# A change to a kernel

A Trainium2 kernel in raw Bass. Each change is traced through the code before it is run; then its result is given, and at the end why.

## The inputs

From the reference program:

~~~python
D_MODEL = 1024
BATCH = 1
SEQ = 512
DEPTH = 2
N_EVEN = (DEPTH + 1) // 2
N_ODD = DEPTH // 2
A_HEADS = 8
A_HEAD_DIM = 64
IDX_HEADS = 4
IDX_DIM = 64
TOPK_MAX = 256
Q_BLOCK = 128
B_HEADS = 4
B_DK = 64
B_DV = 128
GLA_RANK = 16
GLA_TAU = 16.0
GLA_CHUNK = 64
C_WIDTH = D_MODEL
CONV_WIDTH = 31
REL_BUCKETS = 32
REL_MAX_EXACT = 16
REL_MAX_DIST = 128
EPS = 1e-6
A_W = A_HEADS * A_HEAD_DIM
B_KW = B_HEADS * B_DK
B_VW = B_HEADS * B_DV
EVEN_SPLIT = [A_W, A_W, A_W, A_W,
              IDX_HEADS * IDX_DIM, IDX_DIM, IDX_HEADS,
              B_KW, B_KW, B_VW, B_VW, GLA_RANK]
EVEN_COLS = int(sum(EVEN_SPLIT))
ODD_SPLIT = [C_WIDTH, C_WIDTH, C_WIDTH]
ODD_COLS = int(sum(ODD_SPLIT))
MIX_W = A_W + B_VW
kernel_name = "hybrid_dsa_gla_conformer_block"
_drawn_inputs = setup_inputs
def setup_inputs(seed: int = 0) -> dict:
    key = jax.random.key(seed)
    ks = jax.random.split(key, 20)
    f32 = jnp.float32
    nrm = lambda k, shape, s: jax.random.normal(k, shape, f32) * s
    return {
        "x": nrm(ks[0], (BATCH, SEQ, D_MODEL), 1.0),
        "rel_bias": nrm(ks[1], (REL_BUCKETS, A_HEADS), 0.5),
        "norm_even": 1.0 + nrm(ks[2], (N_EVEN, D_MODEL), 0.02),
        "w_in_even": nrm(ks[3], (N_EVEN, D_MODEL, EVEN_COLS), D_MODEL ** -0.5),
        "w_gla_lr": nrm(ks[4], (N_EVEN, GLA_RANK, B_KW), GLA_RANK ** -0.5),
        "b_gla_lr": nrm(ks[5], (N_EVEN, B_KW), 0.1),
        "gla_norm": 1.0 + nrm(ks[6], (N_EVEN, B_DV), 0.02),
        "w_out_even": nrm(ks[7], (N_EVEN, MIX_W, D_MODEL), MIX_W ** -0.5),
        "norm_odd": 1.0 + nrm(ks[8], (N_ODD, D_MODEL), 0.02),
        "w_in_odd": nrm(ks[9], (N_ODD, D_MODEL, ODD_COLS), D_MODEL ** -0.5),
        "conv_w": nrm(ks[10], (N_ODD, CONV_WIDTH, C_WIDTH), CONV_WIDTH ** -0.5),
        "conv_b": nrm(ks[11], (N_ODD, C_WIDTH), 0.02),
        "conv_ln_g": 1.0 + nrm(ks[12], (N_ODD, C_WIDTH), 0.02),
        "conv_ln_b": nrm(ks[13], (N_ODD, C_WIDTH), 0.02),
        "w_out_odd": nrm(ks[14], (N_ODD, C_WIDTH, D_MODEL), C_WIDTH ** -0.5),
        "norm_f": 1.0 + nrm(ks[15], (D_MODEL,), 0.02),
    }
def setup_inputs(seed=0):
    import zlib
    import numpy as np
    out = dict(_drawn_inputs(seed))
    spreads = {}
    factors = {'norm_even': 2.949,
     'b_gla_lr': 2.97,
     'gla_norm': 6.568,
     'norm_odd': 6.336,
     'conv_b': 4.409,
     'conv_ln_g': 7.643,
     'conv_ln_b': 8.0,
     'norm_f': 2.864}
    for name, (base, spread) in spreads.items():
        noise = np.random.default_rng([zlib.crc32(name.encode()), seed]).standard_normal(out[name].shape)
        drawn = base * np.exp(spread * noise) if base else spread * noise
        out[name] = __import__('jax').numpy.asarray(drawn.astype(out[name].dtype))
    for name, factor in factors.items():
        out[name] = (out[name] * factor).astype(out[name].dtype)
    return out
~~~

## The kernel

This version passes the check below. Parts that the changes do not touch are left out, as marked.

~~~python
from contextlib import ExitStack
import concourse.bass as bass
from concourse import mybir
F32 = mybir.dt.float32
F32R = mybir.dt.float32r
BF16 = mybir.dt.bfloat16
I32 = mybir.dt.int32
U8 = mybir.dt.uint8
ALU = mybir.AluOpType
ACT = mybir.ActivationFunctionType
AX = mybir.AxisListType
P = 128
D = 1024
S = 512
KC = D // P
TB = S // P
HALF = S // 2
EPS = 1e-6
AH, AD = 8, 64
IH, ID = 4, 64
BH, DK, DV = 4, 64, 128
RANK = 16
TAU = 16.0
# ... lines 24 to 32 stand in the diff
C_QA, C_KA, C_VA, C_GA = 0, 512, 1024, 1536
C_QI = 2048
C_KI = C_QI + IH * ID
C_WI = C_KI + ID
C_QB = C_WI + IH
C_KB = C_QB + BH * DK
C_VB = C_KB + BH * DK
C_GB = C_VB + BH * DV
C_LR = C_GB + BH * DV
M_KI = ID + RANK + IH
B_FIRST = (4, 5, 6, 7, 0, 1, 2, 3)
def bucket_starts():
    import math
    first = {}
    for d in range(S):
# ... lines 48 to 51 left out
        first.setdefault(b, d)
    return [first[b] for b in range(NB)]
# ... lines 54 to 69 left out
def hybrid_trunk(nc, x, rel_bias, norm_even, w_in_even, w_gla_lr, b_gla_lr, gla_norm, w_out_even,
                 norm_odd, w_in_odd, conv_w, conv_b, conv_ln_g, conv_ln_b, w_out_odd, norm_f, out):
    SLOTS = plan_slots()
    NS = len(SLOTS)
    WSRC = {"e": w_in_even[0], "oe": w_out_even[0], "o": w_in_odd[0], "oo": w_out_odd[0]}
    S_VB, S_QA, S_KA, S_VA, S_GB, S_GA, S_OE, S_ODD, S_OO = 4, 6, 8, 10, 12, 14, 16, 20, 32
    FIRST, evac_by = {}, []
    CHUNK, GATE = {}, {}
    for j, (kind, ks, pieces) in enumerate(SLOTS):
        if kind == "a":
            FIRST[j] = len(evac_by)
            if S_ODD <= j < S_OO:
# ... lines 82 to 93 left out
    def evacs_through(g, who):
        return sum(1 for e in evac_by[:g + 1] if e == who)
# ... lines 96 to 101 left out
    with ctx:
        def sb(name, shape, dt=F32):
            return ctx.enter_context(nc.sbuf_tensor(name, shape, dt))
        def sem(name):
            return ctx.enter_context(nc.semaphore(name))
# ... lines 107 to 109 left out
        hT_hi = sb("hT_hi", [P, KC, S], F32R)
        hT_lo = sb("hT_lo", [P, KC, S], F32R)
        r_x = sb("r_x", [P, 4096])
# ... lines 113 to 124 stand in the diff
        ones = sb("ones", [P, P])
        level_mask = sb("level_mask", [P, 6, P], U8)
        NROW = CW + 4
        pvec = sb("pvec", [P, KC, NROW])
# ... lines 129 to 134 left out
        w_lr = sb("w_lr", [M_KI, BH * DK])
        lwT = sb("lwT", [M_KI, S])
# ... lines 137 to 144 left out
        neg_max = sb("neg_max", [P, TB * AH])
        row_sum = sb("row_sum", [P, TB * AH])
# ... lines 147 to 158 stand in the diff
        kbT = r_qkb[:, 1024:2048]
        gate_a = r_qkb[:].rearrange("p (t d) -> p t d", t=TB)
# ... lines 161 to 163 left out
        relu_b = [r_ka[:, 512 * i:512 * i + 512] for i in range(4)]
        score = {tb: r_va[:, o:o + P * (tb + 1)] for tb, o in ((1, 0), (2, 256), (3, 640))}
        MASK_AT = (0, 128, 384, 768)
        bsum = r_ob[:, 0:1024]
# ... lines 168 to 174 stand in the diff
        iota_p = r_vb[:, 128:256].bitcast(I32)
        ixor = r_vb[:, 256:384].bitcast(I32)
        ixor_up = r_vb[:, 384:512].bitcast(I32)
        ishift = r_vb[:, 512:640].bitcast(I32)
        bias_by_dist = r_vb[0:AH, 1024:1664]
# ... lines 180 to 184 left out
        sq_b = [r_att[:, 512 * i:512 * i + 512] for i in range(TB)]
        conv_y = lambda c: (r_oa if c < 4 else r_ob)[:, 512 * (c % 4):512 * (c % 4) + 512]
        PADW = S + CW - 1
        NPAD = 6
        upad = [(r_va if i < 3 else r_qkb)[:, 576 * (i % 3):576 * (i % 3) + PADW] for i in range(NPAD)]
        sgl = [r_vb[:, 512 * i:512 * i + 512] for i in (0, 1)]
# ... lines 191 to 198 stand in the diff
        sq_junk = r_att[:, D:2 * D]
        AT_REL = KC * NROW + 4
        ROW_NO, ROW_CB, ROW_LG, ROW_LB = CW, CW + 1, CW + 2, CW + 3
        def bias_cols(h, w):
            last = bias_tab[:, h, w - 1:w]
            return bass.AP(last.tensor, last.offset, [list(last.ap[0]), [-1, w]])
# ... lines 205 to 208 left out
        bias_rows = nc.dram_tensor("bias_rows", [AH, S + P], F32, kind="Internal").ap()
        bank = [ctx.enter_context(nc.psum_tensor(f"bank{i}", [P, 512], F32)) for i in range(8)]
# ... lines 211 to 231 left out
        half_squares = sem("half_squares")
# ... lines 233 to 236 left out
        pvec_ready = sem("pvec_ready")
# ... lines 238 to 271 left out
        att_zero = sem("att_zero")
# ... lines 273 to 282 left out
        u_ready = sem("u_ready")
# ... lines 284 to 291 left out
        lnvar_ready = sem("lnvar_ready")
        lnrstd_ready = sem("lnrstd_ready")
# ... lines 294 to 299 stand in the diff
        tap_step = sem("tap_step")
        mixed_b = sem("mixed_b")
# ... lines 302 to 314 left out
        level = lambda lv: [(lv, h) for h in range(BH)]
        FILLS = ["k0", "k1", "kv0", "kv1", "kv2"] + sum((level(lv) for lv in [0] + LEVELS), []) + OB_FILLS
# ... lines 317 to 320 left out
        LAST_FILL = {"k": FILL_NO["k1"], **{lv: FILL_NO[(lv, BH - 1)] for lv in LEVELS}}
        NSTEP = TB * AH
        ATT_S0 = S_GB
        def wait_slot_used(eng, j):
# ... lines 325 to 328 left out
            else:
                eng.wait_ge(half_used, sum(1 for i in range(0, j + 1, 2) if SLOTS[i][0] == "b"))
        def proj_bank(g):
            return bank[g % 4 + (4 if g >= FIRST[S_ODD] else 0)]
        def odd_bank(half, c):
            b = (4 + (FIRST[S_ODD] + c // 2) % 4) if half == 0 else c // 2
# ... lines 335 to 337 left out
            return bank[b][:, HALF * (c % 2):HALF * (c % 2) + HALF]
        def mixed_bank(n):
# ... lines 340 to 345 stand in the diff
            x_rows = x[0].rearrange("(t p) d -> t p d", p=P)
            for t in (0, 1):
                sp.dma_start(x_t[:, t, :], x_rows[t]).then_inc(x_in[t], 16)
            sp.dma_start(even_rows[:], norm_even.rearrange("a (c p) -> (a c) p", p=P)).then_inc(even_in, 16)
            raw_0 = w_raw[0][:].rearrange("p (k n) -> p k n", k=KC)
            src_0 = WSRC["e"].rearrange("(k p) n -> p k n", p=P)[:, :, C_QI:C_QI + 2 * P]
            sp.dma_start(raw_0[:, 0:4, :], src_0[:, 0:4, :]).then_inc(first_raw, 16)
            sp.dma_start(raw_0[:, 4:KC, :], src_0[:, 4:KC, :]).then_inc(raw_in[0], 16)
            for t in (2, 3):
                sp.dma_start(x_t[:, t, :], x_rows[t]).then_inc(x_in[t], 16)
            def load(j):
                kind, ks, pieces = SLOTS[j]
                if j >= 2:
                    sp.wait_ge(lo_ready, j - 1)
                for at, m, c0, n in pieces:
# ... lines 361 to 366 left out
                    sp.dma_start(dst, src).then_inc(raw_in[j % 2], 16)
            load(1)
            sp.dma_start(param_rows[0:CW, :], conv_w[0]).then_inc(params_in, 16)
            for r, v in ((ROW_NO, norm_odd), (ROW_CB, conv_b), (ROW_LG, conv_ln_g), (ROW_LB, conv_ln_b)):
                sp.dma_start(param_rows[r:r + 1, :], v).then_inc(params_in, 16)
            sp.dma_start(small_rows[0:2, :], b_gla_lr[0].rearrange("(a n) -> a n", a=2)).then_inc(params_in, 16)
            sp.dma_start(small_rows[2:3, :], gla_norm).then_inc(params_in, 16)
            sp.dma_start(w_lr[ID + IH:M_KI, :], w_gla_lr[0]).then_inc(params_in, 16)
            sp.dma_start(rel_in_rows[:], rel_bias).then_inc(params_in, 16)
            load(2)
            for j in range(3, NS):
                if j == 4:
                    sp.wait_ge(ki_ready, 1)
                    sp.dma_start(kiT[ID:2 * ID, :], kiT[0:ID, :]).then_inc(ki_twice, 16)
                if j == 5:
                    sp.wait_ge(rev_ready, 1)
                    sp.dma_start(bias_rows, bias_by_dist).then_inc(bias_stored, 16)
                if j in TABLE_HEADS:
                    sp.wait_ge(bias_stored, 16)
                    sp.wait_ge(normed, 2 * TB)
                    h0, h1 = TABLE_HEADS[j]
                    rows = bias_rows[h0:h1, 1:1 + S]
                    src = bass.AP(rows.tensor, rows.offset, [[1, P], [S + P, h1 - h0], [1, S]])
                    sp.dma_start(bias_tab[:, h0:h1, :], src).then_inc(table_in, 16)
# ... lines 391 to 398 stand in the diff
            for t in range(TB):
                for half in range(2):
                    cols = slice(512 * half, 512 * half + 512)
                    sp.wait_ge((y_left, y_right)[half], t + 1)
                    sp.dma_start(out_rows[t][:, cols], x_t[:, t, cols]).then_inc(out_done, 16)
            sp.wait_ge(out_done, 16 * 2 * TB)
        @block.gpsimd
        def _(pool):
            chain = [0]
            def link(ins):
                chain[0] += 1
                ins.then_inc(pool_chain, 1)
                pool.wait_ge(pool_chain, chain[0])
# ... lines 412 to 414 left out
            link(nc.gpsimd.memset(ident[:], 0.0))
            link(affine(ident[:], ident[:], ALU.not_equal, 1.0, -1, 1))
            nc.gpsimd.memset(ones[:], 1.0).then_inc(pool_const, 1)
            link(nc.gpsimd.memset(minus_half[:], -0.5))
# ... lines 419 to 421 left out
            link(nc.gpsimd.memset(neg_mask[:, 0:P], 0.0))
# ... lines 423 to 427 left out
            def rsqrt(first, last, ready, value, done):
                pool.wait_ge(ready, value)
                nc.gpsimd.tensor_tensor(rstd[:, first:last], stat[:, first:last], minus_half[:, first:last],
# ... lines 431 to 441 left out
            def quarter_lo(j, i):
                cols = slice(512 * i, 512 * i + 512)
# ... lines 444 to 480 left out
            def diff(it):
# ... lines 482 to 486 left out
                if it == "k":
                    dv = dst.rearrange("p (b c) -> p b c", c=P)
                    bv = bsum.rearrange("p (b c) -> p b c", c=P)
                    last = bv[:, :, P - 1:P].to_broadcast([P, 8, P])
                    nc.gpsimd.tensor_tensor(dv, last, bv, ALU.subtract).then_inc(diff_ready, 2)
# ... lines 492 to 498 left out
            def add_products(c):
                for k in range(1, POOL_TAPS):
                    n, m = POOL_TAPS * c + k, (POOL_TAPS - 1) * c + k - 1
# ... lines 502 to 505 left out
            for s_ in range(NS):
# ... lines 507 to 516 left out
                if s_ == S_ODD - 1:
# ... lines 518 to 527 left out
                elif s_ + 2 < NS and s_ != 2:
# ... lines 529 to 532 left out
                        diag = score[tb][:, P * tb:P * tb + P]
                        affine(diag, diag, ALU.is_ge, HIDDEN, -1, 1).then_inc(causal_ready, 1)
                    split_lo(s_ + 2)
# ... lines 536 to 542 stand in the diff
                    rsqrt(0, 16, ob_var, 1, ob_rstd)
                if s_ in JOB:
                    add_products(JOB[s_])
# ... lines 546 to 548 left out
        def _(act):
            chain = [0]
            def link(ins):
                chain[0] += 1
                ins.then_inc(act_chain, 1)
                act.wait_ge(act_chain, chain[0])
            def split_hi(j):
# ... lines 556 to 562 left out
                nc.scalar.activation(v(w_hi[j % 3]), v(w_raw[j % 2]), ACT.Copy).then_inc(hi_ready, 1)
            def hT_high(base, order, bank_of, scale):
                for n, c in enumerate(order):
                    act.wait_ge(hT_in_bank, base + n + 1)
                    nc.scalar.activation(hT_hi[:, c, :], bank[bank_of(n)][:], ACT.Copy,
                                         scale=scale(c)).then_inc(hT_hi_ready, 1)
            def half_high(base, half, half_bank, scale, chunks=range(KC)):
                for c in chunks:
                    act.wait_ge(hT_in_bank, base + KC * half + c - c % 2 + 2)
                    nc.scalar.activation(hT_hi[:, c, HALF * half:HALF * half + HALF], half_bank(half, c), ACT.Copy,
                                         scale=scale(c)).then_inc(hT_hi_ready, 1)
            def empty(g, dst, rows=P, scale=1.0, func=ACT.Copy):
                act.wait_ge(group_done, g + 1)
                nc.scalar.activation(dst, proj_bank(g)[0:rows, :], func, scale=scale).then_inc(act_emptied, 1)
# ... lines 577 to 583 left out
            nc.scalar.activation(w_hi[0][:, 0:1024], w_raw[0][:, 0:1024], ACT.Copy).then_inc(first_hi, 1)
# ... lines 585 to 587 left out
            nc.scalar.activation(w_hi[0][:, 1024:2048], w_raw[0][:, 1024:2048], ACT.Copy).then_inc(second_hi, 1)
# ... lines 589 to 591 left out
            for t in (2, 3):
                act.wait_ge(rstd_ready, t + 1)
                nc.scalar.activation(oa[:, t, :], x_t[:, t, 0:512], ACT.Copy, scale=rstd[:, t:t + 1]).then_inc(normed, 1)
                nc.scalar.activation(ob[:, t, :], x_t[:, t, 512:], ACT.Copy, scale=rstd[:, t:t + 1]).then_inc(normed, 1)
            half_high(0, 1, even_bank, even_row)
            split_hi(1)
            def exps(it):
                n = ITEM_NO[it]
                act.wait_ge(diff_ready, 2 * (n + 1))
                nc.scalar.activation(lin[n % 4], lin[n % 4], ACT.Exp, scale=1.0 / TAU).then_inc(exp_ready, 1)
# ... lines 602 to 608 left out
            for s_ in range(S_OE):
# ... lines 610 to 615 left out
                elif s_ == 1:
                    act.wait_ge(group_done, g + 1)
                    nc.scalar.activation(kiT[0:ID, :], proj_bank(g)[0:ID, :], ACT.Copy).then_inc(ki_ready, 1)
                    nc.scalar.activation(lwT[ID:M_KI, :], proj_bank(g)[ID:M_KI, :], ACT.Copy).then_inc(act_emptied, 1)
                elif s_ == 2:
                    empty(g, qbT[:, 0:S], scale=DK ** -0.5)
                    act.wait_ge(wi_T, 1)
                    nc.scalar.activation(wi[:], bank[6][:, 0:TB * (RANK + IH)].rearrange(
                        "p (t c) -> p t c", t=TB)[:, :, 0:IH], ACT.Copy,
                        scale=ID ** -0.5 * IH ** -0.5).then_inc(wi_ready, 1)
# ... lines 626 to 636 left out
                    empty(g + 1, qbT[:, S:], scale=DK ** -0.5)
                    act.wait_ge(z_added, 2)
                    link(nc.scalar.activation(lin[1], lin[0], ACT.Abs))
                    link(nc.scalar.activation(lin[1], lin[1], ACT.Exp, scale=-1.0))
                    nc.scalar.activation(lin[1], lin[1], ACT.Ln, bias=1.0).then_inc(softplus, 1)
                elif s_ == 3:
                    empty(g, kbT[:, 0:S])
                    empty(g + 1, kbT[:, S:])
                    act.wait_ge(bsum_ready, 1)
                    nc.scalar.activation(q_dec, bsum, ACT.Exp, scale=1.0 / TAU).then_inc(exp_ready, 1)
# ... lines 647 to 650 left out
                        empty(g + t, vb[:, t, :])
                    exps("k")
# ... lines 653 to 658 stand in the diff
                    sc = AD ** -0.5 if s_ < S_KA else 1.0
                    empty(g, dst[:, c, :], scale=sc)
                    if its:
                        exps(its[0])
                    empty(g + 1, dst[:, c + 1, :], scale=sc)
# ... lines 664 to 674 left out
                elif s_ >= ATT_S0:
# ... lines 676 to 686 left out
                    if s_ == S_GB + 1:
                        act.wait_ge(act_emptied, evacs_through(FIRST[S_GB] + 3, "act"))
                        nc.scalar.activation(r_vb[:], r_vb[:], ACT.Silu).then_inc(gates_silu, 1)
# ... lines 690 to 694 left out
            def row_squares(base, n0, half, squared=lambda t: None, rows=range(TB)):
                for t in rows:
                    act.wait_ge(dve_emptied, base + TB * half + t + 1)
                    n = TB * half + t
                    if n0 + n:
                        act.wait_ge(half_squares, n0 + n)
                    nc.scalar.activation(sq_junk[:, 0:512], x_t[:, t, 512 * half:512 * half + 512], ACT.Square,
                                         accum_out=half_sq[:, n:n + 1]).then_inc(half_squares, 1)
                    squared(t)
            odd_row = lambda c: pvec[:, c, ROW_NO:ROW_NO + 1]
            for s_ in range(S_OE, S_ODD):
                split_hi(s_ + 2)
                if s_ == S_ODD - 2:
                    row_squares(0, 0, 0)
            row_squares(0, 0, 1, rows=range(TB - 1))
            act.wait_ge(group_done, FIRST[S_ODD - 1] + 2)
            half_high(R_ODD, 0, odd_bank, odd_row)
            row_squares(0, 0, 1, rows=(TB - 1,))
            wait_slot_used(act, S_ODD - 1)
            half_high(R_ODD, 1, odd_bank, odd_row)
            def products(c):
                if c >= 4:
                    act.wait_ge(conv_done, c - 3)
                act.wait_ge(u_ready, c + 1)
                for k in range(POOL_TAPS):
                    tap, m = PE_TAPS + k, (POOL_TAPS - 1) * c + k - 1
                    src, w = upad[c % NPAD][:, tap:tap + S], pvec[:, c, tap:tap + 1]
                    if k == 0:
                        ins = nc.scalar.activation(pool_acc[c % 4], src, ACT.Identity, scale=w,
                                                   bias=pvec[:, c, ROW_CB:ROW_CB + 1])
                    else:
                        if m >= 4:
                            act.wait_ge(pool_added, m - 3)
                        ins = nc.scalar.activation(prod[m % 4], src, ACT.Copy, scale=w)
# ... lines 729 to 733 left out
            for s_ in range(S_ODD, S_OO):
                split_hi(s_ + 2)
# ... lines 736 to 746 stand in the diff
                    nc.scalar.activation(sgl[c % 2], proj_bank(g + 1)[:], ACT.Sigmoid).then_inc(act_emptied, 1)
                    if s_ in JOB:
                        products(JOB[s_])
                else:
# ... lines 751 to 756 stand in the diff
                    if s_ < S_OO - 1:
                        empty(g + 1, gate_s(c + 1), func=ACT.Silu)
            def norm_silu(c):
# ... lines 760 to 762 left out
                nc.scalar.activation(m_bank(c)[:], conv_y(c), ACT.Silu, scale=pvec[:, c, ROW_LG:ROW_LG + 1],
                                     bias=pvec[:, c, ROW_LB:ROW_LB + 1]).then_inc(ln_silu, 1)
            def m_high(c):
                act.wait_ge(m_ready, c + 1)
                nc.scalar.activation(hT_hi[:, c, :], m_bank(c)[:], ACT.Copy).then_inc(hT_hi_ready, 1)
# ... lines 768 to 779 left out
            for s_ in range(S_OO, NS - 2):
                split_hi(s_ + 2)
            def final_left(t):
                act.wait_ge(rstd_ready, 2 * TB + t + 1)
                act.wait_ge(weighted, t + 1)
                nc.scalar.activation(x_t[:, t, 0:512], x_weighted[:, t, 0:512], ACT.Copy,
                                     scale=rstd[:, t:t + 1]).then_inc(y_left, 1)
# ... lines 787 to 790 left out
        def _(dve):
            chain = [0]
            def link(ins):
                chain[0] += 1
                ins.then_inc(dve_chain, 1)
                dve.wait_ge(dve_chain, chain[0])
# ... lines 797 to 802 left out
            def row_variance(t, n0, half):
                dve.wait_ge(half_squares, n0 + TB * half + t + 1)
                v = stat[:, t:t + 1]
                if half == 0:
                    link(nc.vector.tensor_scalar(v, half_sq[:, t:t + 1], 1.0 / D, EPS, ALU.mult, ALU.add))
# ... lines 808 to 810 left out
            def hT_low(base, order, bank_of, scale):
                for n, c in enumerate(order):
                    dve.wait_ge(hT_hi_ready, base + n + 1)
                    nc.vector.scalar_tensor_tensor(
                        out=hT_lo[:, c, :], in0=bank[bank_of(n)][:], scalar=scale(c),
                        in1=hT_hi[:, c, :].bitcast(F32), op0=ALU.mult, op1=ALU.subtract).then_inc(hT_ready, 1)
            def half_low(base, half, half_bank, scale, chunks=range(KC)):
                for c in chunks:
                    dve.wait_ge(hT_hi_ready, base + KC * half + c - c % 2 + 2)
                    cols = slice(HALF * half, HALF * half + HALF)
                    nc.vector.scalar_tensor_tensor(
                        out=hT_lo[:, c, cols], in0=half_bank(half, c), scalar=scale(c),
# ... lines 823 to 838 left out
            nc.vector.tensor_tensor_reduce(out=junk[2], in0=x_t[:, 2, :], in1=x_t[:, 2, :], scale=1.0 / D, scalar=EPS,
# ... lines 840 to 849 left out
            nc.vector.tensor_copy(level_mask[:, 5, :], ident[:]).then_inc(masks_ready, 1)
            dve.wait_ge(params_T, 1)
            nc.vector.tensor_copy(pvec[:], bank[7][:, 0:KC * NROW].rearrange(
                "p (c r) -> p c r", c=KC)).then_inc(pvec_ready, 1)
            nc.vector.tensor_copy(pb3[:, 0:3], bank[7][:, KC * NROW:KC * NROW + 3]).then_inc(pvec_ready, 1)
            nc.vector.tensor_copy(rel_rows[:], bank[7][0:AH, AT_REL:AT_REL + NB]).then_inc(pvec_ready, 1)
            dve.wait_ge(pvec_ready, 3)
            starts = bucket_starts() + [S]
            for b in range(NB):
                lo_d, hi_d = starts[b], starts[b + 1]
                last = nc.vector.tensor_copy(bias_by_dist[:, P + lo_d:P + hi_d],
# ... lines 861 to 925 left out
            def empty_fill(f):
# ... lines 927 to 935 left out
                if isinstance(f, tuple):
                    lv, h = f
                    a = attn[:, TB * h:TB * h + TB, :]
                    dve.wait_ge(att_zero, 1)
# ... lines 940 to 1011 left out
            for n in range(NSTEP):
# ... lines 1013 to 1021 left out
                if n < TB:
                    dve.wait_ge(ob_squared, n + 1)
                    nc.vector.tensor_reduce(stat[:, 4 * n:4 * n + 4], sq_b[n].rearrange("p (h e) -> p h e", h=BH),
# ... lines 1025 to 1032 left out
                if n in range(10, 10 + TB):
                    t = n - 10
                    dve.wait_ge(ob_rstd, 1)
                    heads = ob[:, t, :].rearrange("p (h e) -> p h e", h=BH)
                    link(nc.vector.tensor_tensor(heads, heads, rstd[:, BH * t:BH * t + BH].unsqueeze(2).to_broadcast(
                        [P, BH, DV]), ALU.mult))
# ... lines 1039 to 1069 left out
            odd_row = lambda c: pvec[:, c, ROW_NO:ROW_NO + 1]
# ... lines 1071 to 1092 left out
            for i in range(NPAD):
                ins = nc.vector.memset(upad[i][:, 0:CW - 1], 0.0)
            link(ins)
            chunk_slots = sorted(CHUNK, key=lambda j: CHUNK[j])
            def glu(c):
                g = FIRST[chunk_slots[c]]
# ... lines 1099 to 1109 stand in the diff
                acc, k = bank[c % 3][:], taps[c][i]
                u, w = upad[c % NPAD][:, k:k + S], pvec[:, c, k:k + 1]
                if i:
# ... lines 1113 to 1121 stand in the diff
                ins.then_inc(tap_step, 1)
                count[0] += 1
                tap_no[c, i] = count[0]
            def finish_conv(c):
                dve.wait_ge(tap_step, tap_no[c, len(taps[c]) - 1])
                dve.wait_ge(pool_added, (POOL_TAPS - 1) * (c + 1))
                nc.vector.tensor_tensor(conv_y(c), bank[c % 3][:], pool_acc[c % 4], ALU.add).then_inc(conv_done, 1)
            def pairs(c, n, a, glus={}):
                for i in range(n):
                    if i in glus:
                        glu(glus[i])
                    if c < KC:
# ... lines 1134 to 1141 stand in the diff
            glu(1)
# ... lines 1143 to 1153 stand in the diff
                                               op0=ALU.mult, op1=ALU.add).then_inc(centred, 1)
            dve.wait_ge(lnsq_paired, 2)
# ... lines 1156 to 1188 left out
            def weigh(t, half):
                cols = slice(512 * half, 512 * half + 512)
# ... lines 1191 to 1200 left out
        def _(pe):
            pe.wait_ge(pool_chain, 2)
            def transpose_blocks(order, blocks, ready, bank_of):
                for n, t in blocks:
                    ready(n, t)
                    ins = nc.tensor.transpose(bank[bank_of(n)][:, P * t:P * t + P], hx(t, order[n]), ident[:])
# ... lines 1207 to 1213 left out
            def even_rows_in(t):
# ... lines 1215 to 1218 left out
                for c in range(KC):
                    pe.wait_ge(normed, 2 * t + (1 if c < 4 else 2))
                    ins = nc.tensor.transpose(even_bank(half, c)[:, P * (t % 2):P * (t % 2) + P], hx(t, c), ident[:])
                    if t % 2:
                        ins.then_inc(hT_in_bank, 1)
            def params_transposed():
                pe.wait_ge(params_in, 16 * 9)
                for c in range(KC):
                    nc.tensor.transpose(bank[7][:, NROW * c:NROW * c + NROW], param_rows[0:NROW, P * c:P * c + P],
                                        ident[0:NROW, 0:NROW])
                nc.tensor.transpose(bank[7][:, KC * NROW:KC * NROW + 3], small_rows[:], ident[0:3, 0:3])
                nc.tensor.transpose(bank[7][0:AH, AT_REL:AT_REL + NB], rel_in_rows[:],
                                    ident[0:NB, 0:NB]).then_inc(params_T, 1)
# ... lines 1232 to 1234 left out
            nc.tensor.transpose(bank[2][:, 0:KC], even_rows[:], ident[0:KC, 0:KC]).then_inc(even_T, 1)
# ... lines 1236 to 1238 left out
            def bank_free(g):
# ... lines 1240 to 1242 left out
                if FIRST[S_ODD] <= g < FIRST[S_ODD] + 4:
                    pe.wait_ge(hT_ready, R_ODD + 2 * (g - FIRST[S_ODD]) + 2)
# ... lines 1245 to 1247 left out
                elif evac_by[g - 4] == "val":
                    pe.wait_ge(u_ready, evacs_through(g - 4, "val"))
# ... lines 1250 to 1270 left out
            def unit_b(j, t, part=(0, 4), hT_base=None):
                g = FIRST[j] + t
                ks = SLOTS[j][1]
                first, final = j % 2 == 0, j % 2 == 1
# ... lines 1275 to 1278 left out
                for i in range(*part):
                    k = ks[i]
                    if hT_base is not None:
                        pe.wait_ge(hT_ready, hT_base + (i if first else 4 + i) + 1)
# ... lines 1283 to 1328 left out
            pe.wait_ge(pvec_ready, 3)
# ... lines 1330 to 1401 left out
            def outputs_b(t):
                n = FILL_NO[f"ob{t}0"]
                pe.wait_ge(fill_emptied, FILL_NO[(1, BH - 1)] + 1)
# ... lines 1405 to 1424 left out
            def qk_pair(n):
# ... lines 1426 to 1432 left out
                for c0, c1 in ((0, w // 2), (w // 2, w)):
                    for i in range(2):
                        ins = nc.tensor.matmul(bank[4 + i][:, c0:c1],
                                               qaT[64 * i:64 * i + 64, h // 2, P * tb:P * tb + P],
                                               kaT[64 * i:64 * i + 64, h // 2, c0:c1], start=True, stop=True)
                        if c1 == w:
                            ins.then_inc(qk_done, 1)
            def prob_transpose(n):
# ... lines 1441 to 1444 left out
                for i in range(tb + 1):
                    ins = nc.tensor.transpose(bank[6][:, P * i:P * i + P], prob[n % 2][:, P * i:P * i + P], ident[:])
# ... lines 1447 to 1462 left out
            for s_ in range(3, S_OE):
                slot_ready(s_)
                if SLOTS[s_][0] == "a":
                    for half in range(2):
                        group_a(s_, half, between=among(FILL_IN.get((s_, half), [])))
# ... lines 1468 to 1496 left out
            def odd_rows(half):
                if half:
                    pe.wait_ge(dve_emptied, 2 * TB)
                for t in (2 * half, 2 * half + 1):
                    for c in range(KC):
                        pe.wait_ge(normed, 2 * (TB + t) + (1 if c < 4 else 2))
                        ins = nc.tensor.transpose(odd_bank(half, c)[:, P * (t % 2):P * (t % 2) + P], hx(t, c), ident[:])
                        if t % 2:
                            ins.then_inc(hT_in_bank, 1)
            for s_ in range(S_OE, S_ODD):
                slot_ready(s_)
                for t in range(TB):
                    if s_ == S_ODD - 1 and t == TB - 1:
                        odd_rows(0)
                    unit_b(s_, t, hT_base=R_MIX if s_ < S_OE + 2 and t == 0 else None)
            def group_half(i, half, between={}):
                g = FIRST[S_ODD] + i
                if half == 0:
                    bank_free(g)
                cols = slice(HALF * half, HALF * half + HALF)
                wh = w_hi[S_ODD % 3][:].rearrange("p (k n) -> p k n", k=KC)
                wl = w_lo[S_ODD % 3][:].rearrange("p (k n) -> p k n", k=KC)
                for k in range(KC):
# ... lines 1520 to 1523 left out
                    for q, (w, h) in enumerate(((wh, hT_hi), (wh, hT_lo), (wl, hT_hi))):
                        ins = nc.tensor.matmul(proj_bank(g)[:, cols], w[:, k, P * i:P * i + P], h[:, k, cols],
# ... lines 1526 to 1539 stand in the diff
                ins = nc.tensor.matmul(bank[3][:], ones[:], conv_y(c), start=(c == 0), stop=(c == KC - 1))
                if c == KC - 1:
                    ins.then_inc(mean_done, 1)
            def square_sum(half):
                pe.wait_ge(lnsq_four, half + 1)
                for t in range(TB):
                    ins = nc.tensor.matmul(bank[0][:, t:t + 1], ln_sq[4 * half][:, P * t:P * t + P], ones[:, 0:1],
                                           start=(half == 0 and t == 0), stop=(half == 1), skip_group_check=True)
                if half:
                    ins.then_inc(lnvar_done, 1)
            def spread_rstd():
                pe.wait_ge(lnrstd_ready, 1)
                for t in range(TB):
# ... lines 1553 to 1560 stand in the diff
                for c in LN_SUMS.get(s_, ()):
                    ln_sum(c)
                if s_ == S_ODD:
                    group_half(0, 0)
                    group_half(1, 0, between={5: lambda: odd_rows(1)})
                    group_half(0, 1)
# ... lines 1567 to 1577 stand in the diff
                            signal={3 * c + 3: chunks_used for c in range(KC - 1)})
            def first_chunk_out():
                wh = w_hi[S_OO % 3][:].rearrange("p (k n) -> p k n", k=4)
# ... lines 1581 to 1593 left out
            for s_ in range(S_OO, NS):
# ... lines 1595 to 1623 left out
~~~

## The check

Each version is built for the chip and then run in the instruction-level simulator with its race detector on. The run must end, and the outputs must be finite and agree with the reference within bounds. A version can fail by a data race, a semaphore race, a deadlock, NaN or inf, wrong values, a read of memory that it has not written, or a refusal by the build. The simulator fills memory that was never written with NaN and refuses most reads of bytes that still belong to an earlier tile. The race detector takes semaphore waits and drains, with what follows from them, as order. Queue order serves between TensorE's matmuls and transposes, except in the row-tile case below; on another engine it does not order a compute instruction's write after an earlier compute instruction's read, whatever the distance. It also counts as data races, when nothing orders them, two engines on one PSUM bank and 32-partition quadrant, reads included; two matmuls from different row tiles of one tiling mode into one bank and quadrant; and two Pool instructions in which different Q7 cores both read or both write the same 16 partitions, the cores being counted from each operand's start partition. A wait on an engine's compute instruction covers its earlier compute instructions. Most reads of SBUF or PSUM bytes last written under another tensor's name are refused, padding included.

## Change 1, to the kernel above

~~~diff
--- before.py
+++ after.py
@@ -24,9 +24,10 @@
 TOPK = min(256, S // 4)
 CW = 31
 NB, MAXEX, MAXD = 32, 16, 128
-PE_TAPS, POOL_TAPS = 4, 7
+PE_TAPS, POOL_TAPS = 8, 7
 WARM_START, WARM_ROWS, WARM_LN = 36, 10, 8
-N_PE = (0, 2, 2, 3, 3, 3, 3, 4)
+N_QUADS = (0, 0, 1, 2, 2, 2, 2, 2)
+QUAD_CHUNKS = [c for c in range(8) if N_QUADS[c]]
 NEG = -1.0e30
 HIDDEN = -2.0e38
 TAKEN = -3.0e38
@@ -113,12 +114,12 @@
         r_oa = sb("r_oa", [P, 2048])
         r_ob = sb("r_ob", [P, 2048])
         r_qa = sb("r_qa", [P, 2048])
-        r_ka = sb("r_ka", [P, 2048])
+        r_ka = sb("r_ka", [P, 4 * (S + 4)])
         r_va = sb("r_va", [P, 2048])
         r_vb = sb("r_vb", [P, 2048])
         r_qkb = sb("r_qkb", [P, 2048])
         r_g = sb("r_g", [P, 4096])
-        r_att = sb("r_att", [P, 2048])
+        r_att = sb("r_att", [P, 4 * (S + 4)])
         neg_mask = sb("neg_mask", [P, 1280], BF16)
         ident = sb("ident", [P, P])
         ident_bf = sb("ident_bf", [P, P], BF16)
@@ -147,12 +148,15 @@
         row_inv = sb("row_inv", [P, TB * AH])
         chunk_decay = sb("chunk_decay", [P, 2, TB])
         state = sb("state", [P, TB, 2 * DV])
+        ident_4 = sb("ident_4", [P, 32])
+        quad_rows = sb("quad_rows", [P, 4, 2, KC])
+        quad_w = sb("quad_w", [P, 4, 2, KC])
         x_t = r_x[:].rearrange("p (t d) -> p t d", t=TB)
         bias_tab = r_x[:].rearrange("p (h u) -> p h u", h=AH)
         oa = r_oa[:].rearrange("p (t d) -> p t d", t=TB)
         ob = r_ob[:].rearrange("p (t d) -> p t d", t=TB)
         qaT = r_qa[:].rearrange("p (c t) -> p c t", c=4)
-        kaT = r_ka[:].rearrange("p (c t) -> p c t", c=4)
+        kaT = r_ka[:, 0:2048].rearrange("p (c t) -> p c t", c=4)
         va = r_va[:].rearrange("p (t d) -> p t d", t=TB)
         vb = r_vb[:].rearrange("p (t d) -> p t d", t=TB)
         qbT = r_qkb[:, 0:1024]
@@ -168,7 +172,7 @@
         lin = [r_g[:, 1024 * i:1024 * (i + 1)] for i in range(4)]
         q_dec = r_oa[:, 0:1024]
         k_rows = r_oa[:, 1024:1792].rearrange("p (t c) -> p t c", t=3)
-        attn = r_att[:].rearrange("p (g i) -> p g i", g=BH * TB)
+        attn = r_att[:, 0:2048].rearrange("p (g i) -> p g i", g=BH * TB)
         param_rows = r_att[:, 0:D]
         junk = [r_att[:, D:2 * D], r_qkb[:, 0:D], r_qkb[:, D:2 * D]]
         iota_i = r_vb[:, 0:128].bitcast(I32)
@@ -191,8 +195,8 @@
         x_weighted = r_g[:].rearrange("p (t d) -> p t d", t=TB)
         prod = [r_g[:, 512 * i:512 * i + 512] for i in range(4)]
         pool_acc = [r_g[:, 2048 + 512 * i:2560 + 512 * i] for i in range(4)]
-        tap_diag = [[r_vb[:, 1024 + P * (PE_TAPS * i + k):1024 + P * (PE_TAPS * i + k + 1)]
-                     for k in range(PE_TAPS)] for i in range(2)]
+        quad_diag = [[r_vb[:, 1024 + P * (2 * i + a):1024 + P * (2 * i + a + 1)] for a in range(2)] for i in range(2)]
+        u_rows = [t[:].rearrange("p (g t) -> p g t", g=4) for t in (r_att, r_ka)]
         ln_sq = [(r_qkb if c < 4 else r_va)[:, 512 * (c % 4):512 * (c % 4) + 512] for c in range(KC)]
         gate_s = lambda c: (r_qa if c < 4 else r_ka)[:, 512 * (c % 4):512 * (c % 4) + 512]
         nf_row = r_att[:, 0:D]
@@ -294,6 +298,9 @@
         lnrstd_wide = sem("lnrstd_wide")
         topk_step = sem("topk_step")
         diag_ready = sem("diag_ready")
+        quad_rows_ready = sem("quad_rows_ready")
+        quad_w_in = sem("quad_w_in")
+        u_spread = [sem(f"u_spread{i}") for i in range(2)]
         taps_done = sem("taps_done")
         prod_ready = sem("prod_ready")
         pool_added = sem("pool_added")
@@ -340,6 +347,8 @@
             return (FIRST[S_OE] + n) % 4 if n < 4 else n
         m_bank = lambda c: bank[(2, 3, 0)[c % 3]]
         JOB = {S_ODD + 1 + c: c for c in range(KC)}
+        def quad_no(c):
+            return QUAD_CHUNKS.index(c) + 1
         block = ctx.enter_context(nc.Block())
         @block.sync
         def _(sp):
@@ -391,8 +400,26 @@
                 if j == S_OE + 2:
                     sp.wait_ge(logit_ready, NSTEP)
                     sp.dma_start(x_t, x[0].rearrange("(t p) d -> p t d", p=P)).then_inc(x_again, 16)
-                if j == S_ODD + 4:
-                    sp.wait_ge(half_squares, 2 * TB)
+                if j == 10:
+                    sp.wait_ge(quad_rows_ready, 1)
+                    for g in range(4):
+                        for q in range(4):
+                            sp.dma_start(quad_w[32 * q:32 * q + 32, g, :, :],
+                                         quad_rows[32 * g:32 * g + 32, q, :, :]).then_inc(quad_w_in, 16)
+                if j - S_ODD - 4 in QUAD_CHUNKS:
+                    c = j - S_ODD - 4
+                    sp.wait_ge(u_ready, c + 1)
+                    if quad_no(c) > 2:
+                        sp.wait_ge(taps_done, quad_no(c) - 2)
+                    else:
+                        sp.wait_ge(half_squares, 2 * TB)
+                    w = S + 4 * (N_QUADS[c] - 1)
+                    for g in range(4):
+                        for q in range(4):
+                            sp.dma_start(u_rows[c % 2][32 * q:32 * q + 32, g, 0:w],
+                                         upad[c % NPAD][32 * g:32 * g + 32, q:q + w]).then_inc(u_spread[c % 2], 16)
+                if j == NS - 2:
+                    sp.wait_ge(taps_done, len(QUAD_CHUNKS))
                     sp.dma_start(nf_row, norm_f.rearrange("(a n) -> a n", a=1).to_broadcast([P, D])).then_inc(nf_in, 16)
                 load(j)
             out_rows = out[0].rearrange("(t p) d -> t p d", p=P)
@@ -536,7 +563,7 @@
                 if s_ == 1:
                     pool.wait_ge(params_T, 1)
                     pool.wait_ge(squares, 3)
-                    nc.gpsimd.memset(r_att[:], 0.0).then_inc(att_zero, 1)
+                    nc.gpsimd.memset(r_att[:, 0:2048], 0.0).then_inc(att_zero, 1)
                 for it in ITEM_STEP.get(s_ + 1, []):
                     diff(it)
                 if s_ == 12:
@@ -653,6 +680,13 @@
                 elif S_QA <= s_ < S_VA:
                     its = ITEM_STEP.get(s_ + 1, [])
                     c = 2 * (s_ - S_QA) if s_ < S_KA else 2 * (s_ - S_KA)
+                    if s_ == S_QA:
+                        act.wait_ge(pvec_ready, 3)
+                        nc.scalar.activation(quad_rows[:], pvec[:, :, 0:8].rearrange("p c (a q) -> p q a c", q=4),
+                                             ACT.Copy).then_inc(quad_rows_ready, 1)
+                        for q in range(4):
+                            rows = slice(32 * q, 32 * q + 32)
+                            link(nc.scalar.activation(ident_4[rows, :], ident[rows, rows], ACT.Copy))
                     if s_ == S_KA:
                         act.wait_ge(score_step, 3 * IH)
                     dst = qaT if s_ < S_KA else kaT
@@ -736,11 +770,14 @@
                 g = FIRST[s_]
                 if s_ in CHUNK:
                     c = CHUNK[s_]
-                    if c >= 3:
-                        act.wait_ge(taps_done, c - 2)
-                    for k in range(N_PE[c]):
-                        nc.scalar.activation(tap_diag[c % 2][k], ident[:], ACT.Copy,
-                                             scale=pvec[:, c, k:k + 1]).then_inc(diag_ready, 1)
+                    if c == QUAD_CHUNKS[0]:
+                        act.wait_ge(quad_w_in, 16 * 16)
+                    if c in QUAD_CHUNKS and quad_no(c) > 2:
+                        act.wait_ge(taps_done, quad_no(c) - 2)
+                    for a in range(N_QUADS[c]):
+                        for q in range(4):
+                            nc.scalar.activation(quad_diag[c % 2][a][:, 32 * q:32 * q + 32], ident_4[:], ACT.Copy,
+                                                 scale=quad_w[:, q, a, c:c + 1]).then_inc(diag_ready, 1)
                     if c >= 2:
                         act.wait_ge(u_ready, c - 1)
                     act.wait_ge(group_done, g + 2)
@@ -751,6 +788,8 @@
                     if s_ in JOB:
                         products(JOB[s_])
                     c = GATE[s_]
+                    if c == 4:
+                        act.wait_ge(taps_done, len(QUAD_CHUNKS))
                     empty(g, gate_s(c), func=ACT.Silu)
                     if s_ == S_OO - 2:
                         centre_squares()
@@ -1099,11 +1138,9 @@
                 dve.wait_ge(act_emptied, evacs_through(g + 1, "act"))
                 if c >= NPAD:
                     dve.wait_ge(prod_ready, POOL_TAPS * (c - NPAD + 1))
-                if c > NPAD:
-                    dve.wait_ge(taps_done, c - NPAD)
                 nc.vector.tensor_tensor(upad[c % NPAD][:, CW - 1:PADW], proj_bank(g)[:], sgl[c % 2],
                                         ALU.mult).then_inc(u_ready, 1)
-            taps = [list(range(PE_TAPS + POOL_TAPS, CW)) + list(range(N_PE[c], PE_TAPS)) for c in range(KC)]
+            taps = [list(range(PE_TAPS + POOL_TAPS, CW)) + list(range(4 * N_QUADS[c], PE_TAPS)) for c in range(KC)]
             tap_no = {}
             count = [0]
             def tap(c, i):
@@ -1113,9 +1150,9 @@
                     dve.wait_ge(tap_step, tap_no[c, i - 1])
                 else:
                     dve.wait_ge(u_ready, c + 1)
-                    if N_PE[c]:
-                        dve.wait_ge(taps_done, c)
-                if i or N_PE[c]:
+                    if N_QUADS[c]:
+                        dve.wait_ge(taps_done, quad_no(c))
+                if i or N_QUADS[c]:
                     ins = nc.vector.scalar_tensor_tensor(out=acc, in0=u, scalar=w, in1=acc, op0=ALU.mult, op1=ALU.add)
                 else:
                     ins = nc.vector.tensor_scalar(acc, u, w, None, ALU.mult)
@@ -1134,8 +1171,10 @@
                         tap(c, i)
                     if a + i < len(taps[c - 1]):
                         tap(c - 1, a + i)
-            def alone(c, first, last):
+            def alone(c, first, last, glus={}):
                 for i in range(first, last):
+                    if i in glus:
+                        glu(glus[i])
                     tap(c, i)
             glu(0)
             alone(0, 0, 13)
@@ -1143,11 +1182,22 @@
             alone(0, 13, 16)
             pairs(1, 8, 16, glus={7: 2})
             finish_conv(0)
-            alone(1, 8, 11)
-            GLU_AT = {2: {6: 3}, 3: {4: 4}, 4: {1: 5, 10: 6}, 5: {8: 7}}
-            for c in range(2, KC + 1):
-                pairs(c, 11, 11, GLU_AT.get(c, {}))
-                finish_conv(c - 1)
+            alone(1, 8, 24, glus={20: 3})
+            finish_conv(1)
+            alone(2, 0, 13, glus={10: 4})
+            pairs(3, 7, 13, glus={6: 5})
+            finish_conv(2)
+            alone(3, 7, 9)
+            pairs(4, 7, 9, glus={6: 6})
+            finish_conv(3)
+            pairs(5, 9, 7, glus={7: 7})
+            finish_conv(4)
+            pairs(6, 7, 9)
+            finish_conv(5)
+            pairs(7, 9, 7)
+            finish_conv(6)
+            alone(7, 9, 16)
+            finish_conv(7)
             dve.wait_ge(mean_done, 1)
             for c in range(KC):
                 nc.vector.scalar_tensor_tensor(out=conv_y(c), in0=bank[3][:], scalar=-1.0 / D, in1=conv_y(c),
@@ -1526,14 +1576,17 @@
                                                start=(k == 0 and q == 0), stop=(k == KC - 1 and q == 2))
                 if half:
                     ins.then_inc(group_done, 1)
-            def pe_taps(c):
-                pe.wait_ge(diag_ready, sum(N_PE[:c + 1]))
-                pe.wait_ge(u_ready, c + 1)
+            def quad_taps(c):
+                pe.wait_ge(diag_ready, 4 * sum(N_QUADS[:c + 1]))
+                pe.wait_ge(u_spread[c % 2], 16 * 16 * sum(1 for e in QUAD_CHUNKS if e <= c and e % 2 == c % 2))
                 if c >= 3:
                     pe.wait_ge(conv_done, c - 2)
-                for k in range(N_PE[c]):
-                    ins = nc.tensor.matmul(bank[c % 3][:], tap_diag[c % 2][k], upad[c % NPAD][:, k:k + S],
-                                           start=(k == 0), stop=(k == N_PE[c] - 1))
+                for a in range(N_QUADS[c]):
+                    for g in range(4):
+                        ins = nc.tensor.matmul(bank[c % 3][32 * g:32 * g + 32, :],
+                                               quad_diag[c % 2][a][:, 32 * g:32 * g + 32],
+                                               u_rows[c % 2][:, g, 4 * a:4 * a + S],
+                                               start=(a == 0), stop=(a == N_QUADS[c] - 1), skip_group_check=True)
                 ins.then_inc(taps_done, 1)
             def ln_sum(c):
                 pe.wait_ge(conv_done, c + 1)
@@ -1553,8 +1606,7 @@
                     ins = nc.tensor.matmul(bank[1][:, P * t:P * t + P], rstd[:, t:t + 1].to_broadcast([P, P]), ident[:],
                                            start=True, stop=True)
                 ins.then_inc(lnrstd_wide, 1)
-            TAPS_AFTER = {(4, 0): 3, (5, 0): 4, (6, 0): 5, (7, 0): 6, (8, 1): 7}
-            TAPS_WITHIN = {2: {8: lambda: pe_taps(1)}, 3: {10: lambda: pe_taps(2)}}
+            TAPS_WITHIN = {c + 2: {4: (lambda c=c: quad_taps(c))} for c in QUAD_CHUNKS}
             LN_SUMS = {S_OO - 4: (0, 1, 2, 3), S_OO - 3: (4,), S_OO - 2: (5,)}
             for s_ in range(S_ODD, S_OO):
                 slot_ready(s_)
@@ -1567,11 +1619,7 @@
                     group_half(1, 1)
                 elif s_ < S_OO - 1:
                     group_a(s_, 0, between=TAPS_WITHIN.get(s_ - S_ODD, {}))
-                    if (s_ - S_ODD, 0) in TAPS_AFTER:
-                        pe_taps(TAPS_AFTER[s_ - S_ODD, 0])
                     group_a(s_, 1, between={20: lambda: ln_sum(KC - 2)} if s_ == S_OO - 2 else {})
-                    if (s_ - S_ODD, 1) in TAPS_AFTER:
-                        pe_taps(TAPS_AFTER[s_ - S_ODD, 1])
                 else:
                     group_a(s_, 0, between={1: lambda: ln_sum(KC - 1)})
                     group_a(s_, 1, between={5: lambda: square_sum(0), 7: lambda: square_sum(1), 14: spread_rstd},
~~~

### Trace

1. Hunks in order.
 - Constants: `PE_TAPS` goes from 4 to 8, and `N_QUADS = (0,0,1,2,2,2,2,2)` gives `QUAD_CHUNKS = [2..7]`.
 - `r_ka` and `r_att` grow to 2064 columns, and `kaT`, `attn` and the memset are cut to 2048.
 - New tensors are `ident_4`, `quad_rows` and `quad_w`. New views are `quad_diag` (`r_vb` 1024:1536) and `u_rows` (`r_att`, `r_ka`).
 - Four semaphores are new, as is `quad_no`.
 - SP adds the `quad_w` spread at j=10 and the `u_rows` spreads at j=26..31, and moves `nf_row` to `NS - 2`.
 - ACT builds `quad_rows` and `ident_4` at `S_QA`, builds the diagonals per chunk, and gets a wait before gate 4.
 - DVE drops a `taps_done` wait in `glu` and gets new tap lists and a new schedule.
 - PE replaces `pe_taps` with `quad_taps`, called at slot offset c+2.

2. Arithmetic of the weights. `quad_rows[p,q,a,c]` = pvec[p,c,4a+q]. The DMA gives `quad_w[32q+i,g,a,c]` = pvec[32g+i,c,4a+q]. The diagonal block g has column m = ident_4[p,m]·quad_w[p,g,a,c], and `ident_4[32q+i,m]` is 1 at i=m. The data are `u_rows[32q+i,g,t]` = upad[32g+i,q+t]. The output at partition 32g+i is then the sum over q of w[4a+q]·upad[4a+q+t], which is the sum wanted.

3. Is every column read also written? For c=2, w=512 and only a=0 reads 0:512. For c=3..7, w=516 and a=1 reads 4:516. The source reaches 3+516=519, inside PADW=542. The left pad comes from the memsets, closed by `link(ins)` before any `u_ready`.

4. Operand legality. Each matmul has K=128, M=32, N=512 in fp32: one bank, output starting at partition 0/32/64/96. The Trainium skill (TensorE, packing) allows column tiles there. Each uses all rows, so no two row tiles meet. `start` at a=0 clears bank × written quadrant (PSUM page), so four open groups in four quadrants do not clear one another. The ACT operands start at quadrants with 32 partitions. The `quad_rows` view has three free dims, and the scale `quad_w[:, q, a, c:c+1]` is [P,1].

5. Are the sources of the new tables ready? ACT waits `pvec_ready` 3, which follows `params_T`, issued by PE after `pool_chain` 2, so both `pvec` and `ident` are written. `ident_4` copies are linked. SP waits `quad_rows_ready` 1 before 16 DMAs, and ACT waits `quad_w_in` 256, the full sum, at c=2. SP stands at j=10 until ACT reaches slot 6, where slot 8's data suffice; no cycle.

6. `u_rows` reuse. Spread 4 overwrites `r_att` after `taps_done` 1 (chunk 2); spread 5 needs 2 (chunk 3); spread 7 needs 4 (chunk 5). PE waits 256, 512, 768 for even chunks and likewise for odd ones. Can a later spread fill an earlier count? Spread 4 is issued only after chunk 2's matmuls, which needed 256, so no.

7. First use of the regions. `r_att` last holds `sq_junk`, and spread 2 waits `half_squares` 8. `r_ka` last holds attention keys among the printed lines, and spread 3 waits the same value, long after attention. Unprinted users of these regions cannot be checked. Gate 4 writes `r_ka` after `taps_done` 6. `nf_row` waits for all six too.

8. Diagonal counts. ACT adds 4 per quad: PE waits 4 at c=2, 12 at c=3, 44 at c=7, against sum N_QUADS = 11. Overwriting at c=4 waits `taps_done` 1, which is chunk 2. That matches.

9. Removed wait in `glu`. Chunks 6 and 7 overwrite `upad[0]` and `upad[1]`, last used by chunks 0 and 1, which have no quads and no DMA readers. ACT readers are covered by `prod_ready` 7 and 14. DVE's own reads are covered by `finish_conv(0)` and `finish_conv(1)`, which wait on their last `tap_step`.

10. DVE lists. Lengths are 24, 24, 20, then 16. Chunk 0: 0..15 alone, 16..23 in `pairs(1, 8, 16)`. Chunk 1: 0..7 then 8..23. Chunk 2: 0..12, then 13..19. Chunk 3: 0..6, 7..8, 9..15. Chunk 4: 0..6, 7..15. Chunk 5: 0..8, 9..15. Chunk 6: 0..6, 7..15. Chunk 7: 0..8, 9..15. Every tap occurs once, and each `glu` comes before its chunk's first tap.

11. PSUM banks. Chunk 1 now starts on DVE in bank 1, earlier read by `half_low`. `glu(0)` waits `act_emptied`, behind `group_done`, behind PE's use of all `hT_ready`, so those reads are done. Chunk 2's matmuls in bank 2 follow `u_ready` 3 through SP. Chunk 3 in bank 0 waits `conv_done` 1; chunk 7 in bank 1 waits 5, and chunk 4 was its last user. DVE waits `taps_done` before accumulating.

12. Deadlock trips, first. The map of `CHUNK` is left out; the new offsets and twelve slots agree with chunk c in slot 20+c. PE in slot 24 waits for spread 2. SP needs load(25), with `lo_ready` 24 (slots up to 23), and `u_ready` 3. `glu(2)` is in `pairs(1)` and does not need a quad. ACT at slot 24 waits on `raw_in` for slot 26, loaded just after that spread, and diagonal 4 waits `taps_done` 1. DVE does `glu(3)` before `tap(2,0)` waits for `taps_done` 1. All move on.

13. Middle and last trips. Slot 27: `quad_taps(5)` needs `conv_done` 3 and `u_ready` 6. `glu(5)` comes after `taps_done` 2, and `finish_conv(2)` needs products from slot 23. ACT waits `taps_done` 4 there, which is this very call, fed by diagonals built at slot 25. Slot 29: `quad_taps(7)` needs `conv_done` 5 and spread 7, which needs `u_ready` 8 and `taps_done` 4. `glu(7)` sits in `pairs(5)`, after `taps_done` 4 and slot 27's evacuation. SP's load(30) precedes spread 7 and needs slot 28's low split, available then. ACT at slot 28 runs `products(7)` with `conv_done` 4, from `finish_conv(3)`. ACT at 30 waits 6, met in slot 29. No cycle is found.

14. Late writers. `ln_sq` reuses the `upad` regions, which SP's DMAs read. Those reads precede `u_spread`, hence `taps_done`, which ACT holds at slot 30 and DVE before chunk 7's taps. Ordered.

15. Space. Growth is 64+64+128+256+256 = 768 bytes per partition. The printed large buffers are already heavy, but several declarations are left out and the total cannot be formed.

16. Weighing. No fault follows from the printed lines. The riskiest new access is the cross-partition DMA into `u_rows`, racing earlier matmuls; `sp.wait_ge(taps_done, quad_no(c) - 2)` closes it. Remaining doubt lies in the space total and in unprinted users of `r_ka` and `r_att`. The forecast is a pass.

Verdict before the run: it passes the check (chance of passing: 80 in 100).

### Result

The version passed the check. It also gave the right result on a Trainium2 chip.

## Why change 1 passed

A near version failed with a semaphore race:

~~~text
SemaphoreRace: SP (I-182) increments semaphore 192:u_spread from 256 to 272 and is not ordered after PE (I-5159)'s wait for it >= 256, which can be met by SP (I-161) (incremented it to 16), SP (I-162) (incremented it to 32), SP (I-163) (incremented it to 48), SP (I-164) (incremented it to 64), SP (I-165) (incremented it to 80), SP (I-166) (incremented it to 96), SP (I-167) (incremented it to 112), SP (I-168) (incremented it to 128), SP (I-169) (incremented it to 144), SP (I-170) (incremented it to 160), SP (I-171) (incremented it to 176), SP (I-172) (incremented it to 192), SP (I-173) (incremented it to 208), SP (I-174) (incremented it to 224), SP (I-175) (incremented it to 240), SP (I-176)  [cut]
~~~

From that version to this one:

~~~diff
--- before.py
+++ after.py
@@ -301,5 +301,5 @@
         quad_rows_ready = sem("quad_rows_ready")
         quad_w_in = sem("quad_w_in")
-        u_spread = sem("u_spread")
+        u_spread = [sem(f"u_spread{i}") for i in range(2)]
         taps_done = sem("taps_done")
         prod_ready = sem("prod_ready")
@@ -418,5 +418,5 @@
                         for q in range(4):
                             sp.dma_start(u_rows[c % 2][32 * q:32 * q + 32, g, 0:w],
-                                         upad[c % NPAD][32 * g:32 * g + 32, q:q + w]).then_inc(u_spread, 16)
+                                         upad[c % NPAD][32 * g:32 * g + 32, q:q + w]).then_inc(u_spread[c % 2], 16)
                 if j == NS - 2:
                     sp.wait_ge(taps_done, len(QUAD_CHUNKS))
@@ -1579,5 +1579,5 @@
             def quad_taps(c):
                 pe.wait_ge(diag_ready, 4 * sum(N_QUADS[:c + 1]))
-                pe.wait_ge(u_spread, 16 * 16 * quad_no(c))
+                pe.wait_ge(u_spread[c % 2], 16 * 16 * sum(1 for e in QUAD_CHUNKS if e <= c and e % 2 == c % 2))
                 if c >= 3:
                     pe.wait_ge(conv_done, c - 2)
~~~

The easiest place to break was the count on which PE starts chunk 2's matmuls. The first two spreads, chunk 2 into `r_att` and chunk 3 into `r_ka`, have `quad_no` 1 and 2. They take only `sp.wait_ge(half_squares, 2 * TB)`, besides `u_ready`, so chunk 3's sixteen DMAs can be in flight before PE passes its wait for chunk 2.

In the near version both used one `u_spread`. The message shows it: SP (I-182) goes from 256 to 272, unordered after PE (I-5159)'s wait for >= 256. That I-182 belongs to chunk 3's spread is likely, not named.

`u_spread[c % 2]` separates the two. On semaphore 0 the next spread is chunk 4, held by `taps_done` 1; on semaphore 1 it is chunk 5, held by `taps_done` 2. Those values come from the matmuls of chunks 2 and 3, after PE's waits for 256. Chunks 6 and 7 wait for 3 and 4 in the same way.

The deciding rule is in the message and in the Trainium skill (DMA page): two DMAs in flight on one semaphore can meet a wait before the first has landed. By that page the near version could read stale rows on a chip; not run.

The trace in hindsight. The forecast was right. Step 6 decided it: `taps_done` 1, 2 and 4 hold spreads 4, 5 and 7, and the waits 256, 512, 768 recount per parity. It asks whether a later spread can fill an earlier count, but does not say that spread 3 is unheld and harmless only through its own semaphore. Step 7 closes `r_ka` with "long after attention" and no ordering line. Step 12 takes the `CHUNK` map from left-out lines, step 13's slot 30 for gate 4 rests on the unprinted `GATE` map, and step 15 left the space total open. The pass settles the space doubt and, for the simulator, the unprinted users of `r_ka` and `r_att`; the chip result was right as well.

To carry over. When DMA batches into alternating buffers signal PE, check for each wait whether the next batch on that same semaphore is issued only after the wait has passed, or only after the increments that the wait counts. Where the first two batches are both free to run and a wait is to count the first alone, each buffer needs its own semaphore.
